# A change to a kernel

A Trainium2 kernel in raw Bass. Each change is traced through the code before it is run; then its result is given, and at the end why.

## The inputs

From the reference program:

~~~python
D_MODEL = 1024
BATCH = 1
SEQ = 512
DEPTH = 1
HEAD_DIM = 64
SWA_Q_HEADS = 8
SWA_KV_HEADS = 2
SWA_WINDOW = 128
FOX_HEADS = 8
BLOCK = 128
ROPE_THETA = 10000.0
N_EXPERTS = 32
TOP_K = 4
D_FF_EXPERT = D_MODEL
SWIGLU_LIMIT = 7.0
SWIGLU_ALPHA = 1.702
EPS = 1e-6
NEG = -1e30
ATTN_SCALE = HEAD_DIM ** -0.5
SWA_Q_W = SWA_Q_HEADS * HEAD_DIM
SWA_KV_W = SWA_KV_HEADS * HEAD_DIM
FOX_W = FOX_HEADS * HEAD_DIM
IN_SPLITS = (SWA_Q_W, SWA_KV_W, SWA_KV_W, FOX_W, FOX_W, FOX_W, FOX_HEADS, 2 * D_MODEL)
IN_W = SWA_Q_W + 2 * SWA_KV_W + 3 * FOX_W + FOX_HEADS + 2 * D_MODEL
kernel_name = "hybrid_swa_sink_fox_moe_block"
_drawn_inputs = setup_inputs
def setup_inputs(seed: int = 0) -> dict:
    key = jax.random.key(seed)
    ks = jax.random.split(key, 24)
    f32 = jnp.float32
    def nrm(k, shape, scale):
        return jax.random.normal(k, shape, f32) * scale
    L = DEPTH
    return {
        "x": nrm(ks[0], (BATCH, SEQ, D_MODEL), 1.0),
        "positions": (jnp.arange(SEQ, dtype=jnp.int32)[None, :]
                      + jax.random.randint(ks[1], (BATCH, 1), 0, 4096, dtype=jnp.int32)),
        "norm1_g": 1.0 + nrm(ks[2], (L, D_MODEL), 0.02),
        "w_in": nrm(ks[3], (L, D_MODEL, IN_W), D_MODEL ** -0.5),
        "b_forget": 3.0 + nrm(ks[4], (L, FOX_HEADS), 0.5),
        "b_gate": nrm(ks[5], (L, 2 * D_MODEL), 0.02),
        "q_norm_swa": 1.0 + nrm(ks[6], (L, HEAD_DIM), 0.02),
        "k_norm_swa": 1.0 + nrm(ks[7], (L, HEAD_DIM), 0.02),
        "sinks": nrm(ks[8], (L, SWA_Q_HEADS), 0.5),
        "q_norm_fox": 1.0 + nrm(ks[9], (L, HEAD_DIM), 0.02),
        "k_norm_fox": 1.0 + nrm(ks[10], (L, HEAD_DIM), 0.02),
        "w_o_swa": nrm(ks[11], (L, SWA_Q_W, D_MODEL), SWA_Q_W ** -0.5),
        "w_o_fox": nrm(ks[12], (L, FOX_W, D_MODEL), FOX_W ** -0.5),
        "w_out": nrm(ks[13], (L, D_MODEL, D_MODEL), D_MODEL ** -0.5),
        "norm2_g": 1.0 + nrm(ks[14], (L, D_MODEL), 0.02),
        "w_router": nrm(ks[15], (L, D_MODEL, N_EXPERTS), D_MODEL ** -0.5),
        "b_router": nrm(ks[16], (L, N_EXPERTS), 0.01),
        "w_gate_up": nrm(ks[17], (L, N_EXPERTS, D_MODEL, 2 * D_FF_EXPERT), D_MODEL ** -0.5),
        "b_gate_up": nrm(ks[18], (L, N_EXPERTS, 2 * D_FF_EXPERT), 0.01),
        "w_down": nrm(ks[19], (L, N_EXPERTS, D_FF_EXPERT, D_MODEL), D_FF_EXPERT ** -0.5),
        "b_down": nrm(ks[20], (L, N_EXPERTS, D_MODEL), 0.01),
    }
def setup_inputs(seed=0):
    import zlib
    import numpy as np
    out = dict(_drawn_inputs(seed))
    spreads = {}
    factors = {'b_gate': 4.408,
     'q_norm_swa': 3.457,
     'k_norm_swa': 3.969,
     'sinks': 31.057,
     'k_norm_fox': 3.563,
     'b_gate_up': 8.0,
     'b_down': 8.0}
    for name, (base, spread) in spreads.items():
        noise = np.random.default_rng([zlib.crc32(name.encode()), seed]).standard_normal(out[name].shape)
        drawn = base * np.exp(spread * noise) if base else spread * noise
        out[name] = __import__('jax').numpy.asarray(drawn.astype(out[name].dtype))
    for name, factor in factors.items():
        out[name] = (out[name] * factor).astype(out[name].dtype)
    return out
~~~

## The kernel

This version passes the check below. Parts that the changes do not touch are left out, as marked.

~~~python
from contextlib import ExitStack
import numpy as np
import concourse.bass as bass
from concourse import mybir
F32 = mybir.dt.float32
F32R = mybir.dt.float32r
BF16 = mybir.dt.bfloat16
I32 = mybir.dt.int32
ALU = mybir.AluOpType
ACT = mybir.ActivationFunctionType
AX = mybir.AxisListType
P = 128
HD = 64
ROPE_THETA = 10000.0
TOP_K = 4
LIMIT = 7.0
ALPHA = 1.702
EPS = 1e-6
NEG = -1e30
SCALE = HD ** -0.5
GW = 256
GROUP = 32
N_GROUPS = 3
SLOTS = GROUP * N_GROUPS
MAGIC = 12582912.0
TWO_PI = 2.0 * np.pi
# ... lines 27 to 29 left out
def bc(ap, axis, n):
    new = ap.unsqueeze(axis)
    shape = list(new.shape)
    shape[axis] = n
    return new.broadcast_to(shape)
def hybrid_block(nc, x, positions, norm1_g, w_in, b_forget, b_gate, q_norm_swa, k_norm_swa, sinks,
                 q_norm_fox, k_norm_fox, w_o_swa, w_o_fox, w_out, norm2_g, w_router, b_router,
                 w_gate_up, b_gate_up, w_down, b_down, out):
    T, D = x.shape[1:]
    NB, KD = T // P, D // P
    HF = b_forget.shape[1]
    HQ = sinks.shape[1]
    QW, FW = HQ * HD, HF * HD
    KV = (w_in.shape[2] - QW - 3 * FW - HF - 2 * D) // (2 * HD)
    KVW = KV * HD
    QKV = QW + 2 * KVW + 3 * FW
    E, F = w_gate_up.shape[1], w_down.shape[2]
    F2 = 2 * F
    assert (NB, KD, HQ, HF, KV, E, F, QKV) == (4, 8, 8, 8, 2, 32, 1024, 2304)
    KA, VA, QF = QW, QW + KVW, QW + 2 * KVW
    KF, VF = QF + FW, QF + 2 * FW
    FL, GATE = QKV, QKV + HF
    SWA_H, FOX_H = HQ + KV, 2 * HF
    N_QKV, N_GATE, N_O, N_OUT = QKV // GW, 2 * D // GW, D // GW, D // GW
    G_GATE, G_O = N_QKV, N_QKV + N_GATE
    G_OUT = G_O + N_O
    G_END = G_OUT + N_OUT
    SMALL, N_SMALL = 2 * GROUP, E // 2
    MAX_EXTRA = T * TOP_K // SMALL - 1
    LEVELS = -(-T // SMALL) - 1
    ITEMS = 2 * E + 2
    PAIRS = E // 2 - 1
    MAX_PAIRS = PAIRS + -(-MAX_EXTRA // 2)
    stage_waits = []
    total = [0, 0]
    for g in range(G_END):
        total[g % 2] += 32 if G_O <= g < G_OUT else 16
        stage_waits.append(total[g % 2])
    with ExitStack() as ctx:
# ... lines 69 to 71 left out
            def __init__(self, size):
                self.start, self.end = Region.top, Region.top + size
                self.at = self.start
                Region.top = self.end
                assert self.end <= nc.sbuf_usable_end, (self.end, nc.sbuf_usable_end)
            def rewind(self, offset=0):
                self.at = self.start + offset
            def put(self, name, shape, dt=F32):
                size = int(np.prod(shape[1:])) * (2 if dt == BF16 else 4)
                t = nc.alloc_sbuf_tensor_at(name, shape, dt, offset=self.at)
                self.at += (size + 31) // 32 * 32
                assert self.at <= self.end, (name, self.at - self.end)
                return t
        K = 1024
        stage, hold = Region(48 * K), Region(48 * K)
        xreg, r1, r2, work, const = Region(16 * K), Region(32 * K), Region(36 * K), Region(10 * K), Region(17 * K)
        st_w = stage.put("st_w", [P, 2, KD, GW])
        st_h = stage.put("st_h", [P, 2, KD, GW], F32R)
        st_l = stage.put("st_l", [P, 2, KD, GW], F32R)
        stage.rewind(16 * K)
        qa_lo = stage.put("qa_lo", [P, HQ // 2, T])
        stage.rewind(32 * K)
        qa_hi = stage.put("qa_hi", [P, HQ // 2, T])
        stage.rewind()
        gu_tail = stage.put("gu_tail", [P, 2, F2])
        wdn = stage.put("wdn", [P, 4, 2, D])
        gates_T = hold.put("gates_T", [P, 2 * KD, T])
        o_tok = hold.put("o_tok", [P, NB, QW + FW])
        hold.rewind()
        gu_head = hold.put("gu_head", [P, 6, F2])
        hold.rewind()
        hn_tok = hold.put("hn_tok", [P, NB, D])
        bgu_rows = hold.put("bgu_rows", [E, F2])
        vec_rows = hold.put("vec_rows", [32, P])
        wfl = hold.put("wfl", [P, KD, 32])
        wfl_hl = hold.put("wfl_hl", [P, KD, 64], F32R)
        flT = hold.put("flT", [64, T])
        assert hold.at <= hold.start + 32 * K
        hold.rewind(32 * K)
# ... lines 111 to 114 left out
        hT_h = r1.put("hT_h", [P, KD, T], F32R)
        hT_l = r1.put("hT_l", [P, KD, T], F32R)
# ... lines 117 to 126 left out
        tok = r2.put("tok", [P, NB, QKV])
# ... lines 128 to 166 left out
        HN = SWA_H + FOX_H
# ... lines 168 to 261 left out
        ps = ctx.enter_context(nc.psum_tensor("ps", [P, 8, 512], F32))
# ... lines 263 to 267 left out
        h2_dram = nc.dram_tensor("h2_dram", (T, D), F32, kind="Internal").ap()
# ... lines 269 to 271 left out
        w_in_v = w_in[0].rearrange("(k p) n -> p k n", p=P)
# ... lines 273 to 277 left out
        def sem(name):
            return ctx.enter_context(nc.semaphore(name))
# ... lines 280 to 288 left out
        hT_ps, hT_hi, hT_ready = sem("hT_ps"), sem("hT_hi"), sem("hT_ready")
        rows_ps, vcol_ready, bgu_ready = sem("rows_ps"), sem("vcol_ready"), sem("bgu_ready")
        split_hi, split_lo = sem("split_hi"), sem("split_lo")
        group_done, group_out = sem("group_done"), sem("group_out")
        wfl_hi, wfl_ready, fl_ps = sem("wfl_hi"), sem("wfl_ready"), sem("fl_ps")
        flT_ps, flT_ready = sem("flT_ps"), sem("flT_ready")
# ... lines 295 to 329 left out
        def groups(i):
            return N_GROUPS - i % 2
        def groups_before(i):
            return 3 * i - i // 2
        def lists_before(i):
            return 2 * i - i // 2
        def bigs_before(i):
            return i - i // 2
        def counted(per_pair, at, pair):
            return at if pair is None else pair * per_pair + at
        def gu_chunk(k):
            return gu_head[:, k, :] if k < 6 else gu_tail[:, k - 6, :]
        units = [(c, b, h) for c in range(NB) for b in (0, 1) for h in range(8)]
        NU = len(units)
        QKT = [(s, j) for s in range(4) for j in range((HQ // 2, KV, HF // 2, HF // 2)[s])]
        QKT_BANK = (4, 5, 2, 3)
        def wide_q(fox, h):
            return qf_wide[:, h] if fox else (qa_lo, qa_hi)[h // 4][:, h % 4]
        def turned(s, j):
            bank = ps[:, QKT_BANK[QKT.index((s, j)) % 4], :]
            if s % 2:
                return [((None, kaT, None, kfT)[s][:, j, :], bank, 1.0 if s < 2 else g_fx[:, 1:2])]
            out = []
            for a in (0, 1):
                rows = slice(a * HD, (a + 1) * HD)
                out.append((wide_q(s == 2, 2 * j + a)[rows, :], bank[rows, :], 1.0 if s < 2 else g_fx[rows, 0:1]))
            return out
        def width(n):
            c, fox, _ = units[n]
            return (c + 1) * P if fox else min(c + 1, 2) * P
        block = ctx.enter_context(nc.Block())
        @block.sync
        def _(sp):
            for c in range(NB):
                sp.dma_start(x_tok[:, c, :], x_v[:, c, :]).then_inc(x_in[c], 16)
            for g in range(G_END):
                if g >= 2:
                    sp.wait_ge(split_lo, g - 1)
                dst, s = st_w[:, g % 2], stage_in[g % 2]
                if g < G_O:
                    c0 = g * GW if g < G_GATE else GATE + (g - G_GATE) * GW
                    sp.dma_start(dst, w_in_v[:, :, c0:c0 + GW]).then_inc(s, 16)
                elif g < G_OUT:
                    c0 = (g - G_O) * GW
                    sp.dma_start(dst[:, 0:4], w_oa_v[:, :, c0:c0 + GW]).then_inc(s, 16)
                    sp.dma_start(dst[:, 4:8], w_ob_v[:, :, c0:c0 + GW]).then_inc(s, 16)
                else:
                    c0 = (g - G_OUT) * GW
                    sp.dma_start(dst, w_out_v[:, :, c0:c0 + GW]).then_inc(s, 16)
                if g == 0:
                    sp.dma_start(wfl[:, :, 0:HF], w_in_v[:, :, FL:FL + HF]).then_inc(wfl_in, 16)
                if g == 1:
                    sp.dma_start(bf_bc[:, :], b_forget[0].partition_broadcast(P)).then_inc(small_in, 16)
# ... lines 383 to 393 left out
            def load_gu(e, k):
                src = w_gu_v[e, k] if isinstance(e, int) else w_gu_v[bass.ds(e, 1), k].rearrange("a p n -> (a p) n")
                sp.dma_start(gu_chunk(k), src).then_inc(gu_in[k], 16)
            def load_dn(e, j):
                src = w_dn_v[e, j] if isinstance(e, int) else w_dn_v[bass.ds(e, 1), j].rearrange("a p k n -> (a p) k n")
                sp.dma_start(wdn[:, j, :, :], src).then_inc(dn_in[j], 16)
            sp.wait_ge(m_sum, KD)
            for k in range(6):
                load_gu(0, k)
            sp.wait_ge(split_lo, G_END)
            for k in range(6, KD):
                load_gu(0, k)
            sp.wait_ge(group_done, G_END)
            for j in (0, 1):
                load_dn(0, j)
# ... lines 409 to 418 left out
            def gu_free(k, i, pair=None):
                if k < KD - 1:
                    sp.wait_ge(gu_used[k], counted(2, i, pair))
                else:
                    sp.wait_ge(bank_done, counted(5, groups_before(i), pair))
# ... lines 424 to 443 left out
        def _(pool):
            steps = [0]
            def then(ins):
                steps[0] += 1
                ins.then_inc(pool_step, 1)
                pool.wait_ge(pool_step, steps[0])
# ... lines 450 to 495 left out
            for c in range(NB):
                pool.wait_ge(hs_var, c + 1)
                g.tensor_tensor(hs_r[:, c, :], hs_sum[:, c, :], minus_half[:, c, :], ALU.pow).then_inc(hs_rstd, 1)
            pool.wait_ge(group_done, G_O)
            for half in (0, 1):
                other = slice((1 - half) * HD, (2 - half) * HD)
                for part in (qa_lo, qa_hi):
                    g.memset(part[other, half::2, :], 0.0).then_inc(q_zeroed, 1)
            for half in (0, 1):
                other = slice((1 - half) * HD, (2 - half) * HD)
                g.memset(qf_wide[other, half::2, :], 0.0).then_inc(q_zeroed, 1)
            pool.wait_ge(group_done, G_END)
            g.iota(slot_i[:, 0, :], pattern=[[GROUP, 2], [0, 2], [1, GROUP]], base=0, channel_multiplier=0)
            then(g.iota(slot_i[:, 1, :], pattern=[[0, 4], [1, GROUP]], base=2 * GROUP, channel_multiplier=0))
# ... lines 510 to 512 left out
            def gather(small):
                g.indirect_dma_start(out=xg_a[:, :], out_offset=None, in_=h2_rows[:, :],
                                     in_offset=bass.IndirectOffsetOnAxis(ap=idx_g[:, 0:1], axis=0)).then_inc(xg_in, 16)
                if not small:
                    g.indirect_dma_start(out=xg_b[:, :], out_offset=None, in_=h2_rows[:, :],
                                         in_offset=bass.IndirectOffsetOnAxis(ap=idx_g[0:HD, 1:2], axis=0)).then_inc(xg_in, 16)
# ... lines 519 to 563 left out
        def _(act):
# ... lines 565 to 573 left out
            def split_high(g):
                act.wait_ge(stage_in[g % 2], stage_waits[g])
                if g >= 2:
                    act.wait_ge(group_done, g - 1)
                sc.copy(st_h[:, g % 2], st_w[:, g % 2]).then_inc(split_hi, 1)
            split_high(0)
            act.wait_ge(wfl_in, 16)
            act.wait_ge(consts, 1)
            sc.copy(wfl_hl[:, :, 0:32], wfl[:, :, :]).then_inc(wfl_hi, 1)
            act.wait_ge(vcol_ready, 1)
            for k in range(KD):
                act.wait_ge(hT_ps, k + 1)
                sc.activation(hT_h[:, k, :], ps[:, k % 4, :], ACT.Identity,
                              scale=vcol[:, k:k + 1]).then_inc(hT_hi, 1)
            split_high(1)
            for g in range(G_GATE):
                if g >= 1:
                    split_high(g + 1)
                act.wait_ge(group_done, g + 1)
                sc.copy(tok[:, :, g * GW:(g + 1) * GW],
                        ps[:, g % 2 * 2:g % 2 * 2 + 2, :].rearrange("p b (c n) -> p (b c) n", c=2)).then_inc(group_out, 1)
            for g in range(G_GATE, G_O):
                c = g - G_GATE
                split_high(g + 1)
                if g == G_O - 1:
                    act.wait_ge(c_ps, 1)
                    sc.activation(c_hi[:, :], ps[:, 7, :], ACT.Copy, scale=-1.0 / SCALE)
                    for r in (0, 64):
                        ins = sc.activation(c_rows[r:r + 32, :], ps[r:r + 32, 7, :], ACT.Copy, scale=-1.0 / SCALE)
                    ins.then_inc(c_hi_ready, 1)
                if c < NB:
                    act.wait_ge(group_out, G_GATE)
                    if c >= 1:
                        act.wait_ge(sq_read, c)
                    sc.activation(sq[:, 0:SWA_H * HD], tok[:, c, 0:SWA_H * HD], ACT.Square)
                    sc.activation(sq[:, SWA_H * HD:], tok[:, c, QF:QF + FOX_H * HD], ACT.Square).then_inc(heads_sq, 1)
                if c == 0:
                    act.wait_ge(ang_ready, 1)
                    sc.activation(sin_t[:, :, :], ang[:, :, :], ACT.Sin)
                    sc.activation(cos_t[:, :, :], ang[:, :, :], ACT.Sin, scale=0.5).then_inc(sin_ready, 1)
                if c == 4:
                    act.wait_ge(fl_abs, 1)
                    sc.activation(fl_a[:, :, :], fl_a[:, :, :], ACT.Exp, scale=-1.0).then_inc(fl_exp, 1)
                    act.wait_ge(fl_exp, 1)
                    sc.activation(fl_a[:, :, :], fl_a[:, :, :], ACT.Ln, bias=1.0).then_inc(fl_ln, 1)
                act.wait_ge(group_done, g + 1)
                for d in (0, 1):
                    j = 2 * c + d
                    ins = sc.activation(gates_T[:, j, :], ps[:, g % 2 * 2 + d, :], ACT.Sigmoid,
                                        bias=vcol[:, 16 + j:17 + j])
                ins.then_inc(group_out, 1)
            sc.activation(snk[:, :], zeros[:, 0:HQ], ACT.Exp)
            for n in range(1, len(QKT), 2):
# ... lines 627 to 631 left out
            for n in range(NU):
# ... lines 633 to 638 left out
                if n % 16 == 9:
                    act.wait_ge(snk_in, n // 16 + 1)
                    sc.activation(snk[:, :], snk[:, :], ACT.Exp).then_inc(snk_exp, 1)
            for k in range(KD):
                act.wait_ge(oT_ps, k + 1)
                sc.copy(oT_h[:, k, :], ps[:, k, :]).then_inc(oT_hi, 1)
            split_high(G_O + 1)
            for g in range(G_O, G_OUT):
                if g > G_O:
                    split_high(g + 1)
                for j in (2 * (g - G_O), 2 * (g - G_O) + 1):
                    act.wait_ge(m_sum, j + 1)
                    sc.copy(mT_h[:, j, :], merge_s[:, j % 2, :]).then_inc(m_hi, 1)
            def keep_odd(k):
                act.wait_ge(h2T_ps, k + 1)
                sc.activation(h2T[:, k, :], ps[:, 5, :], ACT.Identity,
                              scale=vcol[:, 8 + k:9 + k]).then_inc(h2T_out[1], 1)
# ... lines 656 to 667 left out
            for c in range(NB):
                sc.activation(h2n[:, c, :], x_tok[:, c, :], ACT.Identity, scale=rstd[:, 1, c:c + 1]).then_inc(h2_ready, 1)
                if c == 1:
                    act.wait_ge(r_shifted, 1)
                    sc.activation(r_ex[:, :, :], r_ex[:, :, :], ACT.Exp).then_inc(r_exp, 1)
            act.wait_ge(gateT_ps, 1)
            sc.copy(gateT[:, :], ps[:, 5, 0:P]).then_inc(gateT_ready, 1)
            def keep_rows(i, pair=None):
                if i > 0:
                    act.wait_ge(gu_turned, counted(5, groups_before(i), pair))
                for n in range(groups(i)):
                    act.wait_ge(bank_done, counted(5, groups_before(i) + n + 1, pair))
                    sc.copy(gu_tok[:, n, :], ps[:, n, :]).then_inc(rows_kept, 1)
            def sigmoid(i, pair=None):
                s = slice(0, groups(i) * GROUP)
                act.wait_ge(g_ready, counted(2, i + 1, pair))
                if i > 0:
                    act.wait_ge(gs_ready, counted(2, i, pair))
                sc.activation(act_s[:, :, s], act_g[:, :, s], ACT.Sigmoid, scale=ALPHA).then_inc(sig_ready, 1)
            def weigh(i, pair=None):
                col = slice(i, i + 1) if pair is None else bass.ds(pair * 2 + i, 1)
                act.wait_ge(consts, 1)
                act.wait_ge(dn_used[3], counted(2, i + 1, pair))
                act.wait_ge(y_free, counted(2, i + 1, pair))
                if i % 2 == 0:
                    sc.activation(y_odd[:, :], ps[HD:P, 5, :], ACT.Identity,
                                  scale=gate_all[HD:P, col, 1:2].rearrange("p a n -> p (a n)")).then_inc(y_odd_ready, 1)
                sc.activation(y_a[:, :], ps[:, 4, :], ACT.Identity,
                              scale=gate_all[:, col, 0:1].rearrange("p a n -> p (a n)")).then_inc(ya_ready, 1)
# ... lines 697 to 714 left out
        def _(dve):
            v = nc.vector
            steps = [0]
            def then(ins):
                steps[0] += 1
                ins.then_inc(dve_step, 1)
                dve.wait_ge(dve_step, steps[0])
            def split_low(g):
                dve.wait_ge(split_hi, g + 1)
                v.tensor_tensor(st_l[:, g % 2], st_w[:, g % 2], st_h[:, g % 2].bitcast(F32),
                                ALU.subtract).then_inc(split_lo, 1)
            dve.wait_ge(squared, NB)
            v.tensor_scalar(ssq[:, 0, :], ssq[:, 0, :], 1.0 / D, EPS, ALU.mult, ALU.add).then_inc(var_ready, 1)
# ... lines 728 to 734 left out
            for k in range(KD):
                dve.wait_ge(hT_hi, k + 1)
                v.scalar_tensor_tensor(out=hT_l[:, k, :], in0=ps[:, k % 4, :], scalar=vcol[:, k:k + 1],
                                       in1=hT_h[:, k, :].bitcast(F32), op0=ALU.mult,
                                       op1=ALU.subtract).then_inc(hT_ready, 1)
            split_low(1)
            dve.wait_ge(wfl_hi, 1)
# ... lines 742 to 744 left out
            v.tensor_copy(bgu[:, :, :].rearrange("p e j -> p j e"),
                          ps[:, 7, :].rearrange("p (j e) -> p j e", e=E)).then_inc(bgu_ready, 1)
            dve.wait_ge(consts, 1)
            v.tensor_reduce(eyes[:, :], ident[:, :].rearrange("p (a e) -> p e a", e=E), AX.X, ALU.add)
# ... lines 749 to 770 left out
            then(v.tensor_tensor(ang[:, :, :], bc(pos_f[:, :], 2, HD // 2), bc(inv[:, :], 1, NB), ALU.mult))
            then(v.tensor_scalar(ang_k[:, :, :], ang[:, :, :], float(1.0 / TWO_PI), MAGIC, ALU.mult, ALU.add))
            then(v.tensor_scalar(ang_k[:, :, :], ang_k[:, :, :], -MAGIC, None, ALU.add))
            for part in (C1, C2, C3):
                then(v.scalar_tensor_tensor(out=ang[:, :, :], in0=ang_k[:, :, :], scalar=-part, in1=ang[:, :, :],
                                            op0=ALU.mult, op1=ALU.add))
            v.tensor_scalar(ang[:, :, :], ang[:, :, :], 3.1415925, -3.1415925, ALU.min, ALU.max).then_inc(ang_ready, 1)
            v.tensor_scalar(sink8[:, :], sink_bc[:, :], 1.0 / SCALE, None, ALU.mult)
            for g in range(2, G_GATE + 1):
                split_low(g)
                if g == G_GATE:
                    dve.wait_ge(flT_ps, 1)
                    v.tensor_copy(flT[:, :], ps[0:64, 6, :]).then_inc(flT_ready, 1)
            dve.wait_ge(fl_ps, 1)
            then(v.tensor_tensor(fl[:, :, :], ps[:, 6, 0:NB * HF].rearrange("p (c h) -> p c h", c=NB),
                                 bc(bf_bc[:, :], 1, NB), ALU.add))
            v.scalar_tensor_tensor(out=fl_a[:, :, :], in0=fl[:, :, :], scalar=-1.0, in1=fl[:, :, :],
                                   op0=ALU.mult, op1=ALU.max).then_inc(fl_abs, 1)
            heads_a = [tok[:, c, 0:SWA_H * HD].rearrange("p (h d) -> p h d", d=HD) for c in range(NB)]
            heads_f = [tok[:, c, QF:QF + FOX_H * HD].rearrange("p (h d) -> p h d", d=HD) for c in range(NB)]
            for g in range(G_GATE, G_O):
                c = g - G_GATE
                split_low(g + 1)
                if c < NB:
                    dve.wait_ge(heads_sq, c + 1)
# ... lines 796 to 845 left out
            def finish_block(u):
                c, b = u // 2, u % 2
                dve.wait_ge(probs, 8 * u + 8)
                sums = den[:, 8 * u:8 * u + 8]
                if b == 0:
                    dve.wait_ge(snk_exp, c + 1)
                    then(v.tensor_tensor(sums, sums, snk[:, :], ALU.add))
                then(v.reciprocal(rden[:, 8 * u:8 * u + 8], sums))
                dve.wait_ge(pv_done, 8 * u + 8)
                v.tensor_tensor(o_tok[:, c, b * QW:(b + 1) * QW].rearrange("p (h d) -> p h d", d=HD),
                                ps[:, 6 + b, :].rearrange("p (h d) -> p h d", d=HD),
                                bc(rden[:, 8 * u:8 * u + 8], 2, HD), ALU.mult).then_inc(o_out, 1)
# ... lines 858 to 884 left out
            def merge_low(j):
                dve.wait_ge(m_hi, j + 1)
                v.tensor_tensor(mT_l[:, j, :], merge_s[:, j % 2, :], mT_h[:, j, :].bitcast(F32),
                                ALU.subtract).then_inc(m_ready, 1)
            for g in range(G_O, G_OUT):
                if g > G_O:
                    split_low(g + 1)
                for d in (0, 1):
                    if d == 0:
                        dve.wait_ge(half_done, g - G_O + 1)
                    else:
                        dve.wait_ge(group_done, g + 1)
                    j, bank = 2 * (g - G_O) + d, (g - G_O) % 2 * 4 + 2 * d
                    if j >= 1:
# ... lines 899 to 908 left out
            def keep_even(k):
                dve.wait_ge(h2T_ps, k + 1)
                v.tensor_scalar(h2T[:, k, :], ps[:, 4, :], vcol[:, 8 + k:9 + k], None, ALU.mult).then_inc(h2T_out[0], 1)
            for m in range(N_OUT):
                if m + 1 < N_OUT:
                    split_low(G_OUT + m + 1)
                dve.wait_ge(group_done, G_OUT + m + 1)
                s, b0 = slice(m * GW, (m + 1) * GW), m % 2 * 2
                v.tensor_tensor(x_tok[:, :, s], x_tok[:, :, s],
                                ps[:, b0:b0 + 2, :].rearrange("p b (c n) -> p (b c) n", c=2), ALU.add).then_inc(x1_ready, 1)
                if m >= 1:
                    keep_even(2 * m - 2)
# ... lines 921 to 962 left out
            def item(i, pair):
                return slice(i, i + 1) if pair is None else bass.ds(pair * 2 + i, 1)
            def choose(i, e, pair=None):
                n = 1 if i % 2 else 2
                for c in range(NB):
                    ins = v.tensor_scalar(sel[:, c, 0:n], slot_of[:, 0:n, :], first_place[:, item(i, pair)],
                                          slot_tab[:, c, e], ALU.add, ALU.is_equal)
                ins.then_inc(sel_ready, 1)
            def pick(i, e, pair=None):
                dve.wait_ge(list_ps, counted(2, i, pair))
                v.tensor_copy(row_now[:, :, :], row_tab[:, :, bass.ds(e, 1), :].rearrange("p c a t -> p c (a t)"))
                choose(i, bass.ds(e, 1), pair)
            def keep_gates(i, pair=None):
                n = 1 if i % 2 else 2
                own_gates = gate_all[:, item(i, pair), 0:n].rearrange("p a n -> p (a n)")
                then_gates(v.tensor_reduce(own_gates, list_v[:, 0:n, 2:5], AX.X, ALU.add), i, 1, pair)
                then_gates(v.scalar_tensor_tensor(out=own_gates, in0=place_of[:, 0:n], scalar=low_place[:, item(i, pair)],
                                                  in1=own_gates, op0=ALU.is_ge, op1=ALU.mult), i, 2, pair)
                v.scalar_tensor_tensor(out=own_gates, in0=place_of[:, 0:n], scalar=end_place[:, item(i, pair)],
                                       in1=own_gates, op0=ALU.is_lt, op1=ALU.mult)
            def then_gates(ins, i, step, pair):
                ins.then_inc(gates_step, 1)
                dve.wait_ge(gates_step, counted(4, 2 * i + step, pair))
            def index(i, pair=None):
                n = 1 if i % 2 else 2
                dve.wait_ge(list_ps, counted(2, i + 1, pair))
                if i > 0:
                    dve.wait_ge(xg_in, counted(48, 16 * lists_before(i), pair))
                v.tensor_reduce(row_f[:, 0:n], list_v[:, 0:n, 0:2], AX.X, ALU.add).then_inc(row_sum, 1)
                dve.wait_ge(row_sum, counted(2, i + 1, pair))
                v.tensor_scalar(idx_g[:, 0:n], row_f[:, 0:n], in_row[:, :], None, ALU.add)
                v.tensor_scalar(idx_all[:, item(i, pair), 0:n].rearrange("p a n -> p (a n)"), row_f[:, 0:n], in_row[:, :], None,
                                ALU.add).then_inc(idx_ready, 1)
            def move_rows(i, pair=None):
                dve.wait_ge(xT_ps, counted(2, i + 1, pair))
                ins = v.tensor_tensor(xT[:, :, 0:2 * GROUP], xT_a, bc(vcol[:, 8:8 + KD], 2, 2 * GROUP), ALU.mult)
                if i % 2 == 0:
                    ins = v.tensor_tensor(xT[:, :, 2 * GROUP:], xT_b, bc(vcol[:, 8:8 + KD], 2, GROUP), ALU.mult)
                ins.then_inc(xT_ready, 1)
            def activate(i, e, pair=None):
# ... lines 1003 to 1013 left out
                dve.wait_ge(gu_out, counted(2, i + 1, pair))
                v.tensor_scalar(act_g[:, :, rows], act_g[:, :, rows], LIMIT, None, ALU.min).then_inc(g_ready, 1)
                v.tensor_scalar(act_u[:, :, rows], act_u[:, :, rows], LIMIT, -LIMIT, ALU.min, ALU.max).then_inc(u_ready, 1)
                dve.wait_ge(sig_ready, counted(2, i + 1, pair))
                v.tensor_tensor(act_g[:, :, rows], act_g[:, :, rows], act_s[:, :, rows], ALU.mult).then_inc(gs_ready, 1)
                dve.wait_ge(gs_ready, counted(2, i + 1, pair))
                dve.wait_ge(u_ready, counted(2, i + 1, pair))
# ... lines 1021 to 1024 left out
            def weigh_odd(i, pair=None):
                col = slice(i, i + 1) if pair is None else bass.ds(pair * 2 + i, 1)
                dve.wait_ge(y_odd_ready, counted(1, bigs_before(i) + 1, pair))
                v.scalar_tensor_tensor(out=y_b[:, :], in0=ps[0:HD, 5, :],
                                       scalar=gate_all[0:HD, col, 1:2].rearrange("p a n -> p (a n)"),
                                       in1=y_odd[:, :], op0=ALU.mult, op1=ALU.add).then_inc(yb_ready, 1)
            def add_bias(c):
                for m in (2 * c, 2 * c + 1):
                    n0 = m % 2 * 512
                    dve.wait_ge(bdn_ps, m + 1)
                    v.tensor_tensor(x_tok[:, c, n0:n0 + 512], x_tok[:, c, n0:n0 + 512], ps[:, 4 + m % 2, :],
                                    ALU.add).then_inc(bdn_out, 1)
# ... lines 1037 to 1128 left out
        def _(pe):
# ... lines 1130 to 1135 left out
            for k in range(KD):
                if k >= 4:
                    pe.wait_ge(hT_ready, k - 3)
                for c in range(NB):
                    if k == 0:
                        pe.wait_ge(hn_ready, c + 1)
                    ins = pe.transpose(ps[:, k % 4, c * P:(c + 1) * P], hn_tok[:, c, k * P:(k + 1) * P], ident[:, :])
                ins.then_inc(hT_ps, 1)
            def rows_times_group(dst, xh, xl, wh, wl, waits):
                n = xh.shape[1]
                for k in range(n):
                    if waits:
                        pe.wait_ge(m_ready, k + 1)
                    pe.matmul(dst, xh[:, k], wh[:, k], start=(k == 0), stop=False)
                    pe.matmul(dst, xh[:, k], wl[:, k], start=False, stop=False)
                    ins = pe.matmul(dst, xl[:, k], wh[:, k], start=False, stop=(k == n - 1))
                return ins
            def group_times_rows(dst, wh, wl, xh, xl):
                n = wh.shape[1]
                for k in range(n):
                    pe.matmul(dst, wh[:, k], xh[:, k], start=(k == 0), stop=False)
                    pe.matmul(dst, wh[:, k], xl[:, k], start=False, stop=False)
                    ins = pe.matmul(dst, wl[:, k], xh[:, k], start=False, stop=(k == n - 1))
                return ins
            def token_group(bank, buffer, xh, xl, waits=False):
                for c in range(NB):
                    dst = ps[:, bank + c // 2, c % 2 * GW:(c % 2 + 1) * GW]
                    s = slice(c * P, (c + 1) * P)
                    ins = rows_times_group(dst, xh[:, :, s], xl[:, :, s], st_h[:, buffer], st_l[:, buffer],
                                           waits and c == 0)
                ins.then_inc(group_done, 1)
            pe.wait_ge(hT_ready, KD)
            for g in (0, 1):
                pe.wait_ge(split_lo, g + 1)
                token_group(2 * g, g, hT_h, hT_l)
            with pe.Fori(0, G_GATE // 2 - 1) as pair:
                for b in (0, 1):
                    pe.wait_ge(split_lo, pair * 2 + (b + 3))
                    pe.wait_ge(group_out, pair * 2 + (b + 1))
                    token_group(2 * b, b, hT_h, hT_l)
            pe.wait_ge(wfl_ready, 1)
            pe.wait_ge(vcol_ready, 1)
            for k in range(KD):
                pe.matmul(ps[0:64, 6, :], wfl_hl[:, k, :], hT_h[:, k, :], start=(k == 0), stop=False)
                ins = pe.matmul(ps[0:64, 6, :], wfl_hl[:, k, :], hT_l[:, k, :], start=False, stop=(k == KD - 1))
            ins.then_inc(flT_ps, 1)
            pe.wait_ge(split_lo, G_GATE)
            pe.wait_ge(group_out, G_GATE - 2)
            token_group(0, 0, hT_h, hT_l)
            pe.wait_ge(flT_ready, 1)
            for c in range(NB):
                ins = pe.matmul(ps[:, 6, c * HF:(c + 1) * HF], flT[:, c * P:(c + 1) * P], c_pick[0:64, :],
                                start=True, stop=True)
            ins.then_inc(fl_ps, 1)
            def gate_group(b):
                for d in (0, 1):
                    s = slice(d * P, (d + 1) * P)
                    ins = group_times_rows(ps[:, 2 * b + d, :], st_h[:, b, :, s], st_l[:, b, :, s], hT_h, hT_l)
                ins.then_inc(group_done, 1)
            with pe.Fori(0, N_GATE // 2 - 1) as pair:
                for b in (0, 1):
                    pe.wait_ge(split_lo, pair * 2 + (G_GATE + b + 1))
                    pe.wait_ge(group_out, pair * 2 + (G_GATE + b - 1))
                    gate_group((G_GATE + b) % 2)
            pe.wait_ge(split_lo, G_O - 1)
            pe.wait_ge(group_out, G_O - 3)
            gate_group((G_O - 2) % 2)
            pe.wait_ge(lf_ready, 1)
            pe.wait_ge(bgu_ready, 1)
            for c in range(NB):
                ins = pe.matmul(ps[:, 7, c * P:T], lf[:, c, :], upto[:, 0:T - c * P], start=(c == 0), stop=(c == NB - 1))
            ins.then_inc(c_ps, 1)
            pe.wait_ge(split_lo, G_O)
            pe.wait_ge(group_out, G_O - 2)
            gate_group((G_O - 1) % 2)
            pe.wait_ge(qk_ready, NB)
            pe.wait_ge(group_out, G_O - 1)
            for n, (s, j) in enumerate(QKT):
                if n >= 4:
                    pe.wait_ge(qkT_out[n % 2], n // 2 - 1)
                for c in range(NB):
                    c0 = (0, None, QF, KF)[s]
                    src = k_dup[:, c, j].rearrange("p a d -> p (a d)") if s == 1 else tok[:, c, c0 + j * P:c0 + (j + 1) * P]
                    ins = pe.transpose(ps[:, QKT_BANK[n % 4], c * P:(c + 1) * P], src, ident[:, :])
                ins.then_inc(qkT_ps, 1)
            def unit_scores(n):
                c, fox, h = units[n]
                w, bank = width(n), n % 4
                if n >= 4:
                    pe.wait_ge(probs, n - 3)
                q = wide_q(fox, h)[:, c * P:(c + 1) * P]
                k0 = (c + 1) * P - w
                kv = kfT[:, h // 2, k0:k0 + w] if fox else kaT[:, h // (HQ // KV), k0:k0 + w]
                pe.matmul(ps[:, bank, 0:w], q, kv, start=True, stop=False)
                if fox:
# ... lines 1231 to 1237 left out
            def unit_transposes(n):
                pe.wait_ge(probs, n + 1)
                if n >= 2:
                    pe.wait_ge(pT_ready, n - 1)
                for kb in range(width(n) // P):
                    ins = pe.transpose(ps[:, 4 + n % 2, kb * P:(kb + 1) * P], p_sb[:, n % 3, kb * P:(kb + 1) * P], ident[:, :])
                ins.then_inc(pT_ps, 1)
            def unit_values(n):
                c, fox, h = units[n]
                u, nk = n // 8, width(n) // P
                pe.wait_ge(pT_ready, n + 1)
                if n % 8 == 0 and u >= 2:
                    pe.wait_ge(o_out, u - 1)
                v0 = VF + h * HD if fox else VA + h // (HQ // KV) * HD
                for kb in range(nk):
                    ins = pe.matmul(ps[:, 6 + fox, h * HD:(h + 1) * HD], pT_sb[:, n % 2, kb * P:(kb + 1) * P],
                                    tok[:, c + 1 - nk + kb, v0:v0 + HD], start=(kb == 0), stop=(kb == nk - 1))
                ins.then_inc(pv_done, 1)
            pe.wait_ge(c_ready, 1)
            pe.wait_ge(q_zeroed, 6)
            pe.wait_ge(group_out, G_O)
            pe.wait_ge(qkT_out[0], (len(QKT) + 1) // 2)
            pe.wait_ge(qkT_out[1], len(QKT) // 2)
            for n in range(NU + 3):
                if n < NU:
                    unit_scores(n)
                if 2 <= n < NU + 2:
                    unit_transposes(n - 2)
                if n >= 3:
                    unit_values(n - 3)
            for k in range(KD):
                if k % 4 == 0:
                    pe.wait_ge(o_out, 2 * NB - 1 + k // 4)
# ... lines 1271 to 1273 left out
            for g in range(G_O, G_OUT):
                pe.wait_ge(split_lo, g + 1)
                if g >= G_O + 2:
                    pe.wait_ge(m_sum, 2 * (g - G_O - 1))
                for d in (0, 1):
                    s = slice(d * P, (d + 1) * P)
                    for branch in (0, 1):
# ... lines 1281 to 1283 left out
                        ins = group_times_rows(ps[:, (g - G_O) % 2 * 4 + 2 * d + branch, :], st_h[:, g % 2, kk, s],
                                               st_l[:, g % 2, kk, s], oT_h[:, kk], oT_l[:, kk])
                    ins.then_inc(group_done if d else half_done, 1)
            def turn_x1(m):
                pe.wait_ge(x1_ready, m + 1)
                for k in (2 * m, 2 * m + 1):
                    if k >= 2:
                        pe.wait_ge(h2T_out[k % 2], k // 2)
                    for c in range(NB):
                        ins = pe.transpose(ps[:, 4 + k % 2, c * P:(c + 1) * P], x_tok[:, c, k * P:(k + 1) * P], ident[:, :])
                    ins.then_inc(h2T_ps, 1)
            def route(m):
                for half in (0, 1):
                    pe.wait_ge(h2T_out[half], m + 1)
                if m % 2 == 0:
                    return
                for k in range(2 * m - 2, 2 * m + 2):
                    rows = slice(k % 4 * E, (k % 4 + 1) * E)
                    ins = pe.matmul(ps[rows, 6, :], w_rt[:, k, :], h2T[:, k, :], start=(m == 1), stop=(m == N_OUT - 1))
                if m == N_OUT - 1:
                    ins.then_inc(lgT_ps, 1)
            for g in range(G_OUT, G_END):
                pe.wait_ge(split_lo, g + 1)
                if g >= G_OUT + 2:
                    pe.wait_ge(x1_ready, g - G_OUT - 1)
                token_group((g - G_OUT) % 2 * 2, g % 2, mT_h, mT_l, waits=(g == G_OUT))
                if g > G_OUT:
                    turn_x1(g - 1 - G_OUT)
# ... lines 1312 to 1339 left out
            def lists(i, pair=None):
                pe.wait_ge(sel_ready, counted(2, i + 1, pair))
                if i > 0:
                    pe.wait_ge(idx_ready, counted(2, i, pair))
                for a in (0,) if i % 2 else (0, 1):
                    for c in range(NB):
                        ins = pe.matmul(list_v[:, a, :], sel[:, c, a, :], row_now[:, c, :], start=(c == 0), stop=(c == NB - 1))
                ins.then_inc(list_ps, 1)
            def turn_rows(i, pair=None):
                pe.wait_ge(xg_in, counted(48, 16 * lists_before(i + 1), pair))
                if i > 0:
                    pe.wait_ge(xT_ready, counted(2, i, pair))
                by_half_a = ps[:, 6, :].rearrange("p (h c g s) -> p c g h s", h=2, c=4, g=2)
                by_half_b = ps[:, 7, 0:256].rearrange("p (h c s) -> p c h s", h=2, c=4)
                for c in range(4):
                    ins = pe.transpose(by_half_a[:, c], xg_a[:, c * P:(c + 1) * P], ident[:, :])
                if i % 2 == 0:
                    for c in range(4):
                        ins = pe.transpose(by_half_b[:, c], xg_b[:, c * P:(c + 1) * P], ident[0:HD, 0:HD])
                ins.then_inc(xT_ps, 1)
            def bias_rows(c):
                pe.wait_ge(gateT_ready, 1)
                pe.wait_ge(b_dn_in, 16 * NB)
                for m in (2 * c, 2 * c + 1):
                    if m >= 2:
                        pe.wait_ge(bdn_out, m - 1)
                    pe.matmul(ps[:, 4 + m % 2, :], gateT[c * E:(c + 1) * E, :],
                              b_dn[c * E:(c + 1) * E, m % 2 * 512:(m % 2 + 1) * 512], start=True, stop=True).then_inc(bdn_ps, 1)
# ... lines 1368 to 1387 left out
            def extras():
                pe.wait_ge(extra_ready, 1)
                pe.wait_ge(gates_step, 3)
                for a, col in enumerate((x_expert, x_first, x_low)):
                    ins = pe.matmul(extra_ps[:, a, :], col[:, :].broadcast_to([E, P]), eyes[0:E, :], start=True, stop=True)
                ins.then_inc(extra_ps_done, 1)
            def turn_gate_up(i, pair=None):
                for n in range(groups(i)):
                    pe.wait_ge(rows_kept, counted(5, groups_before(i) + n + 1, pair))
                    out_v = ps[:, n, :].rearrange("p (j c s) -> p c j s", j=4, c=4)
                    for c in range(4):
                        ins = pe.transpose(out_v[:, c], gu_tok[:, n, c * P:(c + 1) * P], ident[:, :])
                    ins.then_inc(gu_turned, 1)
# ... lines 1401 to 1452 left out
_INS = ["x", "positions", "norm1_g", "w_in", "b_forget", "b_gate", "q_norm_swa", "k_norm_swa", "sinks",
        "q_norm_fox", "k_norm_fox", "w_o_swa", "w_o_fox", "w_out", "norm2_g", "w_router", "b_router",
        "w_gate_up", "b_gate_up", "w_down", "b_down"]
def kernel(**inputs):
# ... lines 1457 to 1461 left out
    for name in _INS:
        a = _np.ascontiguousarray(inputs[name])
        arrays[f"in_{name}_dram"] = a
        args.append(nc.dram_tensor(f"in_{name}_dram", a.shape, mybir.dt.from_np(a.dtype), kind="ExternalInput").ap())
    args.append(nc.dram_tensor("out_0_dram", inputs["x"].shape, F32, kind="ExternalOutput").ap())
# ... lines 1467 to 1470 left out
~~~

## The check

Each version is built for the chip and then run in the instruction-level simulator with its race detector on. The run must end, and the outputs must be finite and agree with the reference within bounds. A version can fail by a data race, a semaphore race, a deadlock, NaN or inf, wrong values, a read of memory that it has not written, or a refusal by the build. The simulator fills memory that was never written with NaN and refuses most reads of bytes that still belong to an earlier tile. The race detector takes semaphore waits and drains, with what follows from them, as order. Queue order serves between TensorE's matmuls and transposes, except in the row-tile case below; on another engine it does not order a compute instruction's write after an earlier compute instruction's read, whatever the distance. It also counts as data races, when nothing orders them, two engines on one PSUM bank and 32-partition quadrant, reads included; two matmuls from different row tiles of one tiling mode into one bank and quadrant; and two Pool instructions in which different Q7 cores both read or both write the same 16 partitions, the cores being counted from each operand's start partition. A wait on an engine's compute instruction covers its earlier compute instructions. Most reads of SBUF or PSUM bytes last written under another tensor's name are refused, padding included.

## Change 1, to the kernel above

~~~diff
--- before.py
+++ after.py
@@ -51,6 +51,9 @@
     FL, GATE = QKV, QKV + HF
     SWA_H, FOX_H = HQ + KV, 2 * HF
     N_QKV, N_GATE, N_O, N_OUT = QKV // GW, 2 * D // GW, D // GW, D // GW
+    N_WIDE = N_QKV // 2
+    QKV_OUT = N_WIDE + N_QKV % 2
+    KH = KD // 2
     G_GATE, G_O = N_QKV, N_QKV + N_GATE
     G_OUT = G_O + N_O
     G_END = G_OUT + N_OUT
@@ -88,6 +91,9 @@
         st_w = stage.put("st_w", [P, 2, KD, GW])
         st_h = stage.put("st_h", [P, 2, KD, GW], F32R)
         st_l = stage.put("st_l", [P, 2, KD, GW], F32R)
+        st_w_wide = [st_w[:, b].rearrange("p (k a) n -> p k (a n)", a=2) for b in (0, 1)]
+        st_h_wide = [st_h[:, b].rearrange("p (k a) n -> p k (a n)", a=2) for b in (0, 1)]
+        st_l_wide = [st_l[:, b].rearrange("p (k a) n -> p k (a n)", a=2) for b in (0, 1)]
         stage.rewind(16 * K)
         qa_lo = stage.put("qa_lo", [P, HQ // 2, T])
         stage.rewind(32 * K)
@@ -366,7 +372,10 @@
                 if g >= 2:
                     sp.wait_ge(split_lo, g - 1)
                 dst, s = st_w[:, g % 2], stage_in[g % 2]
-                if g < G_O:
+                if g < 2 * N_WIDE:
+                    c0 = g // 2 * 2 * GW
+                    sp.dma_start(st_w_wide[g % 2], w_in_v[:, g % 2 * KH:(g % 2 + 1) * KH, c0:c0 + 2 * GW]).then_inc(s, 16)
+                elif g < G_O:
                     c0 = g * GW if g < G_GATE else GATE + (g - G_GATE) * GW
                     sp.dma_start(dst, w_in_v[:, :, c0:c0 + GW]).then_inc(s, 16)
                 elif g < G_OUT:
@@ -589,9 +598,14 @@
             for g in range(G_GATE):
                 if g >= 1:
                     split_high(g + 1)
-                act.wait_ge(group_done, g + 1)
-                sc.copy(tok[:, :, g * GW:(g + 1) * GW],
-                        ps[:, g % 2 * 2:g % 2 * 2 + 2, :].rearrange("p b (c n) -> p (b c) n", c=2)).then_inc(group_out, 1)
+                if g >= 2 * N_WIDE:
+                    act.wait_ge(group_done, g + 1)
+                    sc.copy(tok[:, :, g * GW:(g + 1) * GW],
+                            ps[:, 4:6, :].rearrange("p b (c n) -> p (b c) n", c=2)).then_inc(group_out, 1)
+                elif g % 2:
+                    act.wait_ge(group_done, g + 1)
+                    b0 = (1 - g // 2 % 2) * NB
+                    sc.copy(tok[:, :, (g - 1) * GW:(g + 1) * GW], ps[:, b0:b0 + NB, :]).then_inc(group_out, 1)
             for g in range(G_GATE, G_O):
                 c = g - G_GATE
                 split_high(g + 1)
@@ -602,7 +616,7 @@
                         ins = sc.activation(c_rows[r:r + 32, :], ps[r:r + 32, 7, :], ACT.Copy, scale=-1.0 / SCALE)
                     ins.then_inc(c_hi_ready, 1)
                 if c < NB:
-                    act.wait_ge(group_out, G_GATE)
+                    act.wait_ge(group_out, QKV_OUT)
                     if c >= 1:
                         act.wait_ge(sq_read, c)
                     sc.activation(sq[:, 0:SWA_H * HD], tok[:, c, 0:SWA_H * HD], ACT.Square)
@@ -1164,24 +1178,35 @@
                     ins = rows_times_group(dst, xh[:, :, s], xl[:, :, s], st_h[:, buffer], st_l[:, buffer],
                                            waits and c == 0)
                 ins.then_inc(group_done, 1)
-            pe.wait_ge(hT_ready, KD)
-            for g in (0, 1):
-                pe.wait_ge(split_lo, g + 1)
-                token_group(2 * g, g, hT_h, hT_l)
-            with pe.Fori(0, G_GATE // 2 - 1) as pair:
-                for b in (0, 1):
-                    pe.wait_ge(split_lo, pair * 2 + (b + 3))
-                    pe.wait_ge(group_out, pair * 2 + (b + 1))
-                    token_group(2 * b, b, hT_h, hT_l)
+            def wide_half(w, half):
+                k0 = half * KH
+                for c in range(NB):
+                    dst, rows = ps[:, (1 - w % 2) * NB + c, :], slice(c * P, (c + 1) * P)
+                    for k in range(KH):
+                        if w == 0 and c == 0:
+                            pe.wait_ge(hT_ready, k0 + k + 1)
+                        if w == 0 and c == NB - 1 and half == 0 and k == 0:
+                            pe.wait_ge(bgu_ready, 1)
+                        pe.matmul(dst, hT_h[:, k0 + k, rows], st_h_wide[half][:, k], start=(half == 0 and k == 0), stop=False)
+                        pe.matmul(dst, hT_h[:, k0 + k, rows], st_l_wide[half][:, k], start=False, stop=False)
+                        ins = pe.matmul(dst, hT_l[:, k0 + k, rows], st_h_wide[half][:, k], start=False,
+                                        stop=(half == 1 and k == KH - 1))
+                ins.then_inc(group_done, 1)
+            for w in range(N_WIDE):
+                if w >= 2:
+                    pe.wait_ge(group_out, w - 1)
+                for half in (0, 1):
+                    pe.wait_ge(split_lo, 2 * w + half + 1)
+                    wide_half(w, half)
             pe.wait_ge(wfl_ready, 1)
             pe.wait_ge(vcol_ready, 1)
+            pe.wait_ge(group_out, N_WIDE - 1)
             for k in range(KD):
                 pe.matmul(ps[0:64, 6, :], wfl_hl[:, k, :], hT_h[:, k, :], start=(k == 0), stop=False)
                 ins = pe.matmul(ps[0:64, 6, :], wfl_hl[:, k, :], hT_l[:, k, :], start=False, stop=(k == KD - 1))
             ins.then_inc(flT_ps, 1)
             pe.wait_ge(split_lo, G_GATE)
-            pe.wait_ge(group_out, G_GATE - 2)
-            token_group(0, 0, hT_h, hT_l)
+            token_group(4, 0, hT_h, hT_l)
             pe.wait_ge(flT_ready, 1)
             for c in range(NB):
                 ins = pe.matmul(ps[:, 6, c * HF:(c + 1) * HF], flT[:, c * P:(c + 1) * P], c_pick[0:64, :],
@@ -1195,10 +1220,10 @@
             with pe.Fori(0, N_GATE // 2 - 1) as pair:
                 for b in (0, 1):
                     pe.wait_ge(split_lo, pair * 2 + (G_GATE + b + 1))
-                    pe.wait_ge(group_out, pair * 2 + (G_GATE + b - 1))
+                    pe.wait_ge(group_out, pair * 2 + (QKV_OUT + b - 1))
                     gate_group((G_GATE + b) % 2)
             pe.wait_ge(split_lo, G_O - 1)
-            pe.wait_ge(group_out, G_O - 3)
+            pe.wait_ge(group_out, QKV_OUT + N_GATE - 3)
             gate_group((G_O - 2) % 2)
             pe.wait_ge(lf_ready, 1)
             pe.wait_ge(bgu_ready, 1)
@@ -1206,10 +1231,10 @@
                 ins = pe.matmul(ps[:, 7, c * P:T], lf[:, c, :], upto[:, 0:T - c * P], start=(c == 0), stop=(c == NB - 1))
             ins.then_inc(c_ps, 1)
             pe.wait_ge(split_lo, G_O)
-            pe.wait_ge(group_out, G_O - 2)
+            pe.wait_ge(group_out, QKV_OUT + N_GATE - 2)
             gate_group((G_O - 1) % 2)
             pe.wait_ge(qk_ready, NB)
-            pe.wait_ge(group_out, G_O - 1)
+            pe.wait_ge(group_out, QKV_OUT + N_GATE - 1)
             for n, (s, j) in enumerate(QKT):
                 if n >= 4:
                     pe.wait_ge(qkT_out[n % 2], n // 2 - 1)
@@ -1255,7 +1280,7 @@
                 ins.then_inc(pv_done, 1)
             pe.wait_ge(c_ready, 1)
             pe.wait_ge(q_zeroed, 6)
-            pe.wait_ge(group_out, G_O)
+            pe.wait_ge(group_out, QKV_OUT + N_GATE)
             pe.wait_ge(qkT_out[0], (len(QKT) + 1) // 2)
             pe.wait_ge(qkT_out[1], len(QKT) // 2)
             for n in range(NU + 3):
~~~

### Trace

**Step 1. The hunks.**
- Constants: N_QKV = 9, so N_WIDE = 4, QKV_OUT = 5, KH = 4. G_GATE = 9, G_O = 17, G_OUT = 21, G_END = 25 keep their values.
- Views `st_w_wide`, `st_h_wide`, `st_l_wide` over the two stage buffers, with no new allocation.
- SP: g < 8 loads four k-chunks by 512 columns.
- ACT: four copies of 4 banks into `tok`, then one copy of banks 4:6. `group_out` receives 5 increments where it had 9.
- ACT: the `sq` wait becomes `group_out` 5.
- PE: `wide_half` on banks 4..7 or 0..3; new waits on `hT_ready`, `bgu_ready`, `group_out`; the narrow group moves to banks 4,5.
- PE: five later `group_out` waits are renumbered.

**Step 2. Shapes and layout.** `st_h[:, b]` is [128, 8, 256]. "p (k a) n -> p k (a n)" with a=2 merges a step of 256 with a run of 256, giving a contiguous [128, 4, 512]. The DMA source `w_in_v[:, g % 2 * KH:..., c0:c0 + 2 * GW]` is also [128, 4, 512]. For g=0 it is k 0..3, columns 0..511; for g=1, k 4..7 of the same columns; for g=7, k 4..7, columns 1536..2047. g=8 reaches `elif g < G_O` with c0 = 2048 and width 256. All 2304 columns are covered once, and each load still fills 8 KiB per partition. `split_high` and `split_low` work on the whole buffer, so both views see the same bytes under the same tensors.

**Step 3. Matmul legality and accumulation.** The stationary operand is [128, 128], the moving one [128, 512] F32R, and the output is one 2 KiB bank. The Trainium skill's PSUM page permits 512 fp32 columns in one bank. Could half 1 lose half 0's sum? Each c has its own bank, and `start` is true only at half 0, k=0. No other PE write reaches those four banks between the halves, so the written bits survive. Half 1 uses `hT_h[:, k0 + k]` with k0=4, matching the loaded chunks. The three product terms and the k order per element are unchanged.

**Step 4. Stage buffers.** SP at g waits `split_lo` ≥ g-1, which proves load g-2 was split, including ACT's read through `split_hi`. ACT's `split_high(g)` waits `group_done` ≥ g-1. Each `wide_half` increments `group_done` once, so half number g gives g+1. At g=2, value 1 means half 0 of w=0 finished with buffer 0. At g=5, value 4 means the half with g=3 finished with buffer 1. At g=8, value 7 covers g=6. `split_low` follows `split_hi`, so st_l has the same protection. PE waits `split_lo` 2w+half+1: 1 and 2 for w=0, 5 and 6 for w=2, 7 and 8 for w=3. These match g+1.

**Step 5. First wide group and the early phase.** The wait for all eight `hT_ready` is gone. For c=0, half 0 waits 1..4 and half 1 waits 5..8 before reading each k. DVE increments `hT_ready` on the `hT_l` write after `dve.wait_ge(hT_hi, k + 1)`, so both halves of the split are present. c=1..3 follow in PE order after those waits. ACT and DVE may still read banks 0..3, but w=0 writes 4..7. Does w=1 collide with those reads? It comes after `hT_ready` 8, which covers DVE's and ACT's last reads.

**Step 6. Bank 7 and the early rows.** DVE reads `ps[:, 7, :]` into `bgu`. The first `wide_half` write of bank 7 is c=3, half 0, k=0, directly after `pe.wait_ge(bgu_ready, 1)`. The vector rows' bank is in left-out lines, but ACT waits `vcol_ready` before its first `hT_hi`, so `hT_ready` 1 implies that the vcol column values were written. PE's row transposes precede the printed hT loop. Can this wait hang? DVE needs `split_low(1)`, hence `split_high(1)`, which has no `group_done` wait; it also needs `wfl_hi`, which ACT issues before the hT loop. None needs w=0 to finish. The few unseen DVE lines there are unchanged, and PE has no printed work between that they could await. It closes.

**Step 7. ACT and PE cycle.** ACT g=0 copies nothing. At g=1, `split_high(2)` waits 1, then `group_done` 2; it copies banks 4..7 into columns 0..511 and gives `group_out` 1. At g=2, only `split_high(3)`, wait 2. At g=3, wait 3, then 4; banks 0..3, `group_out` 2. At g=5, wait 5, then 6; banks 4..7, `group_out` 3. At g=7, wait 7, then 8; banks 0..3, `group_out` 4. PE w=2 waits `group_out` 1 and w=3 waits 2, exactly the copy that last read their banks. While ACT copies w=0, PE is in 0..3. No cycle forms: `split_high(g+1)` is issued before ACT waits for group g, so PE's next half always has data. `tok` and four PSUM banks are both [128, 4, 512]; 2048 elements lie below the ScalarE page's 4K PSUM limit.

**Step 8. Forget logits and narrow group.** Bank 6 was last read by the w=2 copy. `pe.wait_ge(group_out, N_WIDE - 1)` is 3 and covers banks 4..7. The fl matmuls use bank 6 while ACT may copy 0..3. `token_group(4, 0)` writes banks 4 and 5, uses buffer 0 for g=8, and waits `split_lo` 9. ACT then waits `group_done` 9 and copies `ps[:, 4:6, :]` with the old token rearrangement, giving `group_out` 5. DVE's `flT` copy comes after `split_low(9)`, which needs `split_high(9)` and `group_done` 8, available before the narrow group ends. PE writes bank 6 again only after `flT_ready`.

**Step 9. Gate groups.** The output of gate g gives `group_out` g-3. The new wait is (g-9)+4 = g-5, meaning gate g-2 was read. g=9: wait 4, banks 2,3, just freed by w=3's copy. g=10: wait 5, banks 0,1. g=11: wait 6, gate 9 read. g=14: wait 9. g=15: 10; g=16: 11. Bank 7 for `c_ps` was freed at `group_out` 3, passed long before. Before the QKT transposes the wait is 12: gate 15's banks 2,3 are free, and banks 4,5 were freed at 5. Scores wait 13, the final value, covering gate 16's banks 0,1 and all of `tok`.

**Step 10. Remaining consumers.** `act.wait_ge(group_out, QKV_OUT)` is 5, all of `tok`. DVE's head work follows `heads_sq`. `group_done` still totals 9 at the end of QKV, so Pool's `group_done` 17 and the later waits keep their meaning. Every printed old `group_out` count is renumbered; left-out lines could hold another and are not judged.

**Step 11. Weighing.** No fault follows from the printed lines. The riskiest new access is w=0's write of bank 7 beside DVE's bias read, closed by `pe.wait_ge(bgu_ready, 1)`; next is fl's bank 6, closed by `group_out` 3. The forecast is a pass, with a little doubt left for unseen counts and early bank uses.

Verdict before the run: it passes the check (chance of passing: 90 in 100).

### Result

The version passed the check. It also gave the right result on a Trainium2 chip.

## Why change 1 passed

A near version failed with a data race:

~~~text
PsumBankConflict: PSUM bank conflict (core 0): PE WRITE(ps) and the earlier Activation READ(ps) both use PSUM bank 0, partitions 0-31, and nothing orders them: the earlier instruction is Activation instruction #15 and engine PE is only synchronized with Activation instructions through #14.
Prior Instruction I-968 : ACT Activation wait:S[hT_ps]>=5 out=[dt.float32r@hT_h_69_set+2048:[[4096, 128], [1, 512]]] in=[dt.float32@ps_set:[[4096, 128], [1, 512]], 0, dt.float32@vcol_136_set+4:[[32, 128], [1, 1]], 0] func=ActivationFunctionType.Identity  update:S[hT_hi]++1
[cut]
~~~

From that version to this one (the hunks that bear on the fault; 2 others are left out):

~~~diff
--- before.py
+++ after.py
@@ -602,8 +602,8 @@
                     act.wait_ge(group_done, g + 1)
                     sc.copy(tok[:, :, g * GW:(g + 1) * GW],
-                            ps[:, 0:2, :].rearrange("p b (c n) -> p (b c) n", c=2)).then_inc(group_out, 1)
+                            ps[:, 4:6, :].rearrange("p b (c n) -> p (b c) n", c=2)).then_inc(group_out, 1)
                 elif g % 2:
                     act.wait_ge(group_done, g + 1)
-                    b0 = g // 2 % 2 * NB
+                    b0 = (1 - g // 2 % 2) * NB
                     sc.copy(tok[:, :, (g - 1) * GW:(g + 1) * GW], ps[:, b0:b0 + NB, :]).then_inc(group_out, 1)
             for g in range(G_GATE, G_O):
@@ -1182,8 +1182,10 @@
                 k0 = half * KH
                 for c in range(NB):
-                    dst, rows = ps[:, w % 2 * NB + c, :], slice(c * P, (c + 1) * P)
+                    dst, rows = ps[:, (1 - w % 2) * NB + c, :], slice(c * P, (c + 1) * P)
                     for k in range(KH):
                         if w == 0 and c == 0:
                             pe.wait_ge(hT_ready, k0 + k + 1)
+                        if w == 0 and c == NB - 1 and half == 0 and k == 0:
+                            pe.wait_ge(bgu_ready, 1)
                         pe.matmul(dst, hT_h[:, k0 + k, rows], st_h_wide[half][:, k], start=(half == 0 and k == 0), stop=False)
                         pe.matmul(dst, hT_h[:, k0 + k, rows], st_l_wide[half][:, k], start=False, stop=False)
@@ -1192,6 +1194,4 @@
                 ins.then_inc(group_done, 1)
             for w in range(N_WIDE):
-                if w == 1:
-                    pe.wait_ge(bgu_ready, 1)
                 if w >= 2:
                     pe.wait_ge(group_out, w - 1)
~~~

The fragile place is the start of `wide_half` for w=0. PE's last transpose (k=7) waits only `hT_ready` 4, and c=0, k=0 then adds only `hT_ready` 1. ACT and DVE may therefore still be reading `ps[:, k % 4, :]` for k = 4..7, which are banks 0..3.

`dst = ps[:, (1 - w % 2) * NB + c, :]` sends w=0 to banks 4..7. By the time w=1 reaches banks 0..3, half 1 of w=0 has waited for `hT_ready` 8. Each `hT_ready` follows DVE's wait on `hT_hi`, so ACT's reads are covered as well. Bank 7, which DVE reads into `bgu`, is guarded by `pe.wait_ge(bgu_ready, 1)` before c=3.

The near version used `w % 2 * NB + c`, so w=0 wrote bank 0. Its message names ACT's read of bank 0 with `S[hT_ps]>=5` and output offset 2048 = 4 * 512, which is k=4. PE was ordered only through the preceding ACT instruction, k=3, matching `hT_ready` 4. The PE instruction is not printed; it is likely the first w=0 matmul.

The deciding rule is the stated check, that two engines on one bank and quadrant need an order. The Trainium skill's PSUM page gives the same rule for the chip. The near version on a chip: not run.

The trace in hindsight. The forecast was right. Step 5 decided it: w=0 writes banks 4..7 while banks 0..3 are still being read, and w=1 comes after `hT_ready` 8. Step 6 closed bank 7 with `bgu_ready`, and steps 7 to 9 recounted the `group_out` values 1 to 13 correctly. Steps 6 and 10 touched left-out lines: the bank of the early row transposes, and any unseen `group_out` wait. The simulator pass settles those for the checker, and the chip run gave the right result. The last step ranked bank 7 as the riskiest access. The near version's run instead shows the choice of banks for w=0, already covered in step 5, to be the place that broke.

To carry over. When a per-chunk wait replaces a wait for all chunks before a matmul group, check that the group's PSUM banks are not still being read for later chunks. A wait that covers the operands of chunk k does not free the banks of chunks after k.
